# A change to a kernel

A Trainium2 kernel in raw Bass. Each change is traced through the code before it is run; then its result is given, and at the end why.

## The inputs

From the reference program:

~~~python
D_MODEL = 1024
BATCH = 1
SEQ = 256
DEPTH = 2
N_A_LAYERS = DEPTH // 2
N_B_LAYERS = DEPTH - N_A_LAYERS
PLE_DIM = 256
SSM_DIM = D_MODEL
SSM_GROUP_DIM = 16
SSM_GROUPS = SSM_DIM // SSM_GROUP_DIM
SSM_STATE = 64
SSM_CHUNK = 128
N_HEADS = 8
HEAD_DIM = 64
Q_BLOCK = 128
REL_BUCKETS = 32
REL_MAX_EXACT = REL_BUCKETS // 2
REL_MAX_DIST = 128
D_FF = 2816
CONV_WIDTH = 3
NEG_INF = -1e30
EPS = 1e-6
A_HEADS = 8
A_KV_HEADS = 2
A_WIDTH = A_HEADS * HEAD_DIM
A_KV_WIDTH = A_KV_HEADS * HEAD_DIM
IDX_HEADS = 4
IDX_DIM = 64
IDX_SCALE = (IDX_HEADS * IDX_DIM) ** -0.5
TOPK_MAX = 256
POOL_WINDOWS = (2, 4, 8, 16)
POOL_GROUP = 128
POOL_WIDTH = POOL_GROUP * len(POOL_WINDOWS)
EVEN_MIX_WIDTH = A_WIDTH + POOL_WIDTH
EVEN_IN_COLS = A_WIDTH + 2 * A_KV_WIDTH + IDX_HEADS * IDX_DIM + IDX_DIM + IDX_HEADS + POOL_WIDTH
C_HEADS = 16
C_WIDTH = C_HEADS * HEAD_DIM
D_FF_2 = -(-8 * D_MODEL // (3 * 256)) * 256
N_EVEN = (DEPTH + 1) // 2
N_ODD = DEPTH // 2
def setup_inputs(seed=0):
    out = dict(first_inputs(seed))
    for name, value in second_inputs(seed + 1).items():
        if name != "x":
            out[name + "_2"] = value
    return out
def setup_inputs(seed=0):
    import zlib
    import numpy as np
    out = dict(_drawn_inputs(seed))
    spreads = {}
    factors = {'ssm_norm': 3.835,
     'ssm_lambda_re': 8.0,
     'lambda_q1': 3.418,
     'lambda_k1': 4.62,
     'lambda_q2': 2.94,
     'lambda_k2': 4.326,
     'ple_norm': 3.691,
     'ev_q_norm_g_2': 8.0,
     'ev_k_norm_g_2': 8.0}
    for name, (base, spread) in spreads.items():
        noise = np.random.default_rng([zlib.crc32(name.encode()), seed]).standard_normal(out[name].shape)
        drawn = base * np.exp(spread * noise) if base else spread * noise
        out[name] = __import__('jax').numpy.asarray(drawn.astype(out[name].dtype))
    for name, factor in factors.items():
        out[name] = (out[name] * factor).astype(out[name].dtype)
    return out
~~~

## The kernel

This version passes the check below. Parts that the changes do not touch are left out, as marked.

~~~python
import math
from contextlib import ExitStack
import numpy as np
import concourse.bass as bass
from concourse import mybir
P = 128
D = 1024
T = 256
KT = D // P
TT = T // P
FF = 2816
STEPS = FF // (2 * P)
# ... lines 13 to 27 left out
STAGES = [("w_in", 4), ("glu", 8), ("ffn0", 3 * STEPS), ("ple0", 5), ("kvq", 12), ("wo", 4),
          ("ffn1", 3 * STEPS), ("ple1", 5), ("evin", 7), ("evout", 4), ("ffn2", 3 * STEPS),
          ("qkv", 12), ("out", 4), ("ffn3", 3 * STEPS)]
START, BANK, N_SLOTS, _u = {}, {}, 0, 0
for _name, _n in STAGES:
    START[_name], BANK[_name] = N_SLOTS, _u
    N_SLOTS += _n
    _u += {"ffn": 2 * STEPS, "ple": 4}.get(_name[:3], _n)
UNITS = ["s5", "ffn0", "ple0", "q", "kv", "diff", "ffn1", "ple1", "even", "mixed", "ffn2",
         "odd", "stick", "ffn3"]
UNIT = {n: i for i, n in enumerate(UNITS)}
SET = dict(s5=1, ffn0=0, ple0=0, q=1, kv=0, diff=1, ffn1=0, ple1=0, even=1, mixed=1,
           ffn2=0, odd=0, stick=1, ffn3=0)
GAINS = ["ssm", "ffn0", "ple0", "kv", "q", "ffn1", "ple1", "even", "ffn2", "odd", "ffn3"]
# ... lines 42 to 49 left out
MIX = 15264
# ... lines 51 to 84 left out
        self.sem, self.n, self.i, self.per = sem, 0, None, 0
# ... lines 86 to 110 left out
    def wait(self, name, k=1):
# ... lines 112 to 121 left out
def program(nc, a, out):
# ... lines 123 to 125 left out
    with ctx:
# ... lines 127 to 129 left out
        with nc.sbuf_tensor("s5_work", [P, 2, SPLIT, 2048], f32) as s5_work:
# ... lines 131 to 139 left out
        with nc.sbuf_tensor("mix_r", [P, MIX], f32r) as mix_r:
            pass
        mix = sb("mix", [P, MIX])
        with nc.sbuf_tensor("s5_cm", [P, 2, 2, PAIRS, 32], f32) as s5_cm:
# ... lines 144 to 158 left out
        def sem(name):
            if name not in sems:
                sems[name] = ctx.enter_context(nc.semaphore(name))
            return sems[name]
# ... lines 163 to 179 left out
        (s_cs, s_sn, s_in, s_k0, s_dg, s_tmat, s_prep, s_small, s_r) = carve(
            (PAIRS, P), (PAIRS, P), (2, 2, KT * P), (KT, P), (4, P), (P,), (3, PAIRS), (20, PAIRS), (4, P))
        def batches(v):
            return v.rearrange("p (n k a t) -> p n k a t", n=2, k=2, t=P)
        s_z, s_m = batches(s5_work[:, 0, 2]), batches(s5_work[:, 1, 2])
        s_pc, s_ps = batches(s5_work[:, 0, 0]), batches(s5_work[:, 1, 0])
        def flat(v):
            return v.rearrange("p a b -> p (a b)")
        def halves(v, n=32):
            return v.rearrange("p (k a b) -> p k a b", k=2, b=n)
        s_cc = [halves(flat(s_cs)[:, i:i + 1024], GDIM) for i in (2048, 3072)]
        s_cn, s_t0 = (halves(flat(s_sn)[:, i:i + 1024], GDIM) for i in (2048, 3072))
        s_t1, s_bn = (halves(s5_work[:, 0, 1, i:i + 1024], GDIM) for i in (0, 1024))
        s_bt, s_abn = halves(ring[:, 5]), halves(s5_work[:, 0, 0, 0:1024], GDIM)
        s_craw = halves(flat(s_cs)[:, 2048:4096])
        ssm_x = s5_work[:, 1, 1].rearrange("p (k t) -> p k t", k=KT)
        s_y = s5_work[:, 0, 1].rearrange("p (k t) -> p k t", k=KT)
        s_dg_late = s5_work[:, 1, 1, 0:512].rearrange("p (j t) -> p j t", j=4)
        s_ab = s_in[:, 0].rearrange("p k (a b) -> p k a b", b=32)
        def own(v, h):
            return v[STATE * h:STATE * h + STATE], slice(GDIM * h, GDIM * h + GDIM)
        def y_bank(m):
            return side[:, m % 2, 0:T]
        def skip(m):
            return s_dg[:, m] if m < 4 else s_dg_late[:, m - 4]
        (f_u, f_c, f_gg, f_h, f_pe) = carve((4, 258), (4, T), (2, T), (2, T), (4, T))
        gate_ps, val_ps, h_ps = side[:, 0, 0:T], side[:, 1, 0:T], side[:, 1, T:2 * T]
        (d_k, d_q, d_v, d_bias, d_tmp, d_sq, d_l, d_a, d_at, d_st, d_half) = carve(
            (KT, T), (KT, T), (TT, D), (HEADS, T), (3, 2 * T), (2, 2 * T), (2, 2 * T), (2, T),
            (2, 2 * T), (64,), (P,))
        at = KT * T * 2 + TT * D + HEADS * T + 12 * T + 8 * T + 64 + P
        d_row = d_a.rearrange("p a b -> p (a b)")[0:HEADS, 0:384]
        d_oh = d_sq.rearrange("p a b -> p (a b)")[0:33, 0:384 + HEADS]
        (e_v, e_k, e_q, e_l, e_a, e_at, e_mask, e_st, e_causal, e_pl, e_tmp, e_sq, e_half, e_w, e_rel, e_m8, e_cnt,
         e_pw, e_u, e_pa, e_pb) = carve(
            (TT, P), (T,), (4, T), (2, 2 * T), (2, 2 * T), (4, 2 * T), (2, T), (64,), (2, T), (3, T), (3, 2 * T),
            (2, 2 * T), (P,), (TT, 4), (T,), (8,), (4, T), (4, P), (4, 16 + T), (4, 16 + T), (4, 16 + T))
        e_room = (TT * P + 5 * T + 16 * T + 2 * T + 64)
        e_pwn = e_at[:, 0].rearrange("p (g d) -> p g d", g=4)
        (k_k, k_q, k_v, k_mask, k_tri, k_z, k_t, k_b, k_a) = carve(
            (KT, T), (KT, T), (TT, D), (384,), (P,), (3, 768), (2, 768), (2, 768), (2, 768))
        at = 2 * KT * T + TT * D + 384 + P + 5 * 768
        k_lo = [mix_r[:, at + 768 * i:at + 768 * i + 768] for i in range(2)]
# ... lines 223 to 235 stand in the diff
                   START["evout"] + 3: mix_r[:, e_room + 4240:e_room + 6288]}
        def weights_hi(s):
            return last_hi[s] if s in last_hi else w_hi[:, s % SPLIT]
        def weights_lo(s):
            return last_lo[s] if s in last_lo else w_lo[:, s % SPLIT]
        def head_bank(h):
            return acc[:, h - 6] if h >= 6 else aux[h % 2]
        def head_normed(h):
            return sq[:, h] if h < 4 else head_bank(h)[:, 0:T]
        def glu_bank(m):
            return up[m % 4] if m % 4 < 2 else acc[:, m % 4 - 2].rearrange("p (a t) -> p a t", a=2)
        def heads(v):
            return v.rearrange("p (e q) -> p e q", e=2)
        def by_parity(v):
            return v.rearrange("p (j s) -> p s j", s=2)
        def split(v):
            return v.rearrange("p (s j) -> p s j", s=2)
        def hi(name):
            return opnd[SET[name]][:, 0]
        def lo(name):
            return opnd[SET[name]][:, 1]
        block = ctx.enter_context(nc.Block())
        @block.sync
        def _(sp):
            def load(r, slot):
                sp.dma_start(ring[:, r], a["stream"][slot].rearrange("a p n -> (a p) n")).then_inc(ring_full[r], 16)
            sp.dma_start(par[:], a["par"]).then_inc(dma["par"], 16)
            sp.dma_start(x[:], a["x"]).then_inc(dma["x"], 16)
            sp.dma_start(s_in[:, 1], a["s5_b"].rearrange("p r m t -> p r (m t)")).then_inc(dma["s5_mat"], 16)
            load(0, slice(0, 1))
            sp.dma_start(s_craw, a["s5_c"]).then_inc(dma["s5_c"], 16)
            for s in range(1, RING - 1):
                load(s, slice(s, s + 1))
            sp.wait_ge(sem("k0_ps"), 1)
            load(RING - 1, slice(RING - 1, RING))
            def steady(first, turns):
                with sp.Fori(0, turns) as i:
                    for r in range(RING):
                        sp.wait_ge(sem("w_ready"), i * RING + (first - RING + r + 1))
                        load(r, bass.ds(i * RING + (first + r), 1))
            def listed(first, end):
                for s in range(first, end):
                    sp.wait_ge(sem("w_ready"), s - RING + 1)
# ... lines 279 to 290 left out
            steady(done, (N_SLOTS - done) // RING)
            listed(N_SLOTS // RING * RING, N_SLOTS)
# ... lines 293 to 298 left out
        def _(pool):
            c = Counts(pool, sem)
            def low_part(s, k=0):
                c.wait("w_hi_ready")
                if s == START["evout"] + 1:
# ... lines 304 to 333 left out
                c.up(nc.gpsimd.tensor_tensor(z[:, 1], z[:, 1], m[:, 0], ALU.subtract), "s5_sum")
            first = START["glu"] + 4
            c.wait("w_hi_ready", first - START["glu"] - 2)
            c.wait("w_ready", first)
            low_part(first)
            borders = {START[f] + 2: u for f, u in (("ffn0", "ffn0"), ("ple0", "ple0"), ("kvq", "q"), ("ffn1", "ffn1"),
                                                    ("ple1", "ple1"), ("evin", "even"), ("ffn2", "ffn2"),
                                                    ("qkv", "odd"), ("ffn3", "ffn3"))}
            def low_parts(first, end):
                cuts = [first] + [s for s in sorted(borders) if first < s < end] + [end]
                for a, b in zip(cuts, cuts[1:]):
                    if a in borders:
                        pool.wait_ge(sem("lo_ready"), KT * (UNIT[borders[a]] + 1))
                    steady(a, b)
            def steady(first, end):
                if end - first < 2 * RING:
                    for s in range(first, end):
                        low_part(s)
                    return
                turns = (end - first) // RING
                with pool.Fori(0, turns) as i:
                    c.enter(i, w_hi_ready=RING, w_ready=RING)
                    for k in range(RING):
                        low_part(first, k)
                    c.leave(turns)
                for s in range(first + turns * RING, end):
                    low_part(s)
            def by_vector(k):
                c.wait("w_hi_ready", k)
                c.wait("w_ready", k)
            low_parts(START["glu"] + SPLIT + 2, START["kvq"] + 3)
            by_vector(1)
            low_parts(START["kvq"] + 4, START["wo"] + 2)
            by_vector(2)
            low_parts(START["ffn1"], START["evout"])
            c.wait("pool_in", 2)
            src, dst = e_u, e_pb
            for g in range(4):
                wdt = 2 ** g
                c.up_and_wait(nc.gpsimd.tensor_tensor(dst[:, g:, 16:], src[:, g:, 16:], src[:, g:, 16 - wdt:16 + T - wdt],
                                                      ALU.add), "pool_step")
                src, dst = dst, e_pa if g % 2 == 0 else e_pb
            pool.wait_ge(dma["causal"], 48)
# ... lines 377 to 383 stand in the diff
            A = nc.scalar.activation
            ahead = [START["glu"] + 2]
            def high_part(s, i=None):
                dyn = 0 if i is None else i
                act.wait_ge(ring_full[s % RING], dyn * 16 + 16 * (s // RING + 1))
                if s == START["glu"] + 2:
                    act.wait_ge(sem("s5_p"), 3 * 4)
                elif s == START["glu"] + 3:
                    act.wait_ge(sem("s5_prod"), 2 * KT)
                elif s == START["glu"] + 4:
                    act.wait_ge(sem("s5_p"), 3 * KT)
                elif s == START["wo"] + 2:
                    act.wait_ge(sem("qk_ready"), len(DIFF_NORMED))
                elif s == START["wo"] + 3:
                    act.wait_ge(sem("diff_scores"), HEADS)
                elif s == START["evout"] + 1:
                    act.wait_ge(sem("qk_ready"), 8 + 2)
# ... lines 401 to 406 stand in the diff
                    act.wait_ge(sem("z_ps"), 8)
                elif s in (START["ple0"] + 4, START["ple1"] + 4):
                    act.wait_ge(sem("mm_done"), s - 5)
                elif s in (START["ffn1"], START["ffn3"]):
                    act.wait_ge(sem("mm_done"), s - 3)
                elif s >= START["glu"] + SPLIT:
                    if s == START["glu"] + 2 * SPLIT:
                        act.wait_ge(sem("lo_ready"), KT * (UNIT["s5"] + 1))
                    act.wait_ge(sem("mm_done"), dyn * RING + (s - SPLIT + 1))
                c.up(A(weights_hi(s), ring[:, s % RING], ACT.Copy), "w_hi_ready")
            def high_parts_to(s):
                while ahead[0] <= min(s, N_SLOTS - 1):
                    high_part(ahead[0])
                    ahead[0] += 1
            def new_operand(name, squares=True):
                for m in range(KT):
                    c.up(A(hi(name)[:, m], x[:, m], ACT.Copy, scale=gain(name, m)), "hi_ready")
                    if squares:
                        c.up(A(sq[:, m], x[:, m], ACT.Square), "sq_ready")
            def root_tables():
                nc.scalar.preload_act_table_set("natural_log_exp_and_others")
            def rms(tokens=False, folded=True):
                c.wait("ssq")
                if folded:
                    c.up(A(rstd[:], aux[1][:, 0:T], ACT.Copy), "ssq_sb")
                    c.wait("ssq_all")
                c.up_and_wait(A(rstd[:], aux[1][:, 0:T], ACT.Ln, scale=1.0 / ((QUAD if folded else 1) * D), bias=eps),
                              "act_step")
                c.up(A(rstd[:], rstd[:], ACT.Exp, scale=-0.5), "rstd")
                if tokens:
                    c.wait("tok_ps")
                    c.up(A(tok[:, 2:4], aux[0][:, 0:2], ACT.Copy), "rstd_tok")
            act.dma_start(s_prep, a["s5_par"]).then_inc(dma["s5_par"], 16)
            act.dma_start(s_tmat, a["tmat"]).then_inc(dma["s5_t"], 16)
            act.wait_ge(dma["s5_par"], 16)
            w = s_small
            c.up(A(w[:, 0], s_prep[:, 2], ACT.Exp), "dt")
            c.wait("s5_mu")
            c.up(A(w[:, 8], w[:, 1], ACT.Exp), "mag")
            c.up(A(w[:, 9], w[:, 1], ACT.Exp, scale=2.0), "mag")
            c.wait("s5_turn")
            c.up(A(w[:, 6], w[:, 4], ACT.Sin, scale=TWO_PI), "s5_sc")
            c.up(A(w[:, 7], w[:, 4], ACT.Sin, scale=TWO_PI / 2), "s5_sc")
# ... lines 450 to 543 left out
            high_parts_to(START["glu"] + 2)
# ... lines 545 to 547 left out
            high_parts_to(START["glu"] + 3)
            s5_act(6)
            s5_act(7)
            high_parts_to(START["glu"] + 4)
# ... lines 552 to 555 left out
            for m in range(KT):
                s = START["glu"] + m
                high_parts_to(s + 2)
# ... lines 559 to 562 left out
                if m == KT - 1:
                    root_tables()
                    high_parts_to(s + 3)
                operand_tile("ffn0", m)
            def ffn(l, end):
# ... lines 568 to 573 left out
                def slot(k, i=None):
                    if i is None:
                        high_parts_to(S + k + 3)
# ... lines 577 to 581 left out
                high_parts_to(S + 2)
# ... lines 583 to 594 left out
                if end:
                    root_tables()
                    high_parts_to(S + 34)
# ... lines 598 to 603 left out
            def ple(l, end):
                S = START[f"ple{l}"]
                high_parts_to(S + 4)
                rms()
                for g in range(3):
# ... lines 609 to 611 left out
                    high_parts_to(S + g + 4)
# ... lines 613 to 620 left out
                high_parts_to(S + 7)
            def residual(name, S, lead=2, groups=range(4)):
                for j, g in enumerate(groups):
                    for m in (2 * g, 2 * g + 1):
                        high_parts_to(S + j + (lead if j == 0 else 3 if j == 3 else min(lead, 3)))
# ... lines 626 to 638 left out
            ffn(0, "ple0")
# ... lines 640 to 643 left out
            high_parts_to(S + 2)
# ... lines 645 to 665 left out
            for t in range(2, DIFF_HALVES):
# ... lines 667 to 684 left out
                if t % 2 == 0 and 4 <= t < 24:
                    high_parts_to(S + t // 2 + 2)
                if t == 23:
                    high_parts_to(S + 15)
# ... lines 689 to 694 left out
            residual("ffn1", START["wo"], lead=4, groups=WO_DONE)
            act.dma_start(f_pe[:, 0:2], a["p1"]).then_inc(dma["pe1"], 16)
            pe_operand(1)
            ffn(1, "ple1")
            ple(1, "even")
            S = START["evin"]
            high_parts_to(S + 2)
# ... lines 702 to 721 left out
            def even_probs_copy(n):
                h, qb = n // 2, n % 2
                c.wait("at_ps")
                if h >= 2:
                    act.wait_ge(sem("pv"), h - 1)
# ... lines 727 to 729 left out
                    c.up(A(dst, src, ACT.Copy), "at_sb")
            def even_scaled(n):
                c.wait("sum_inv")
                e = 1
                nk, b = P * (n % 2 + 1), n % 2
                L = e_l[:, b].rearrange("p (c k) -> p c k", c=2)[:, e, 0:nk]
                c.up(A(e_a[:, b].rearrange("p (c k) -> p c k", c=2)[:, e, 0:nk], L, ACT.Copy,
                       scale=e_st[:, 48 + 2 * b + e:49 + 2 * b + e]), "probs_e1")
            high_parts_to(S + 3)
            even_square(0)
            high_parts_to(S + 4)
            even_root(0)
            index_relu(0)
            high_parts_to(S + 5)
            index_relu(1)
            act.wait_ge(dma["causal"], 48)
            c.up(A(e_pwn, e_pw, ACT.Copy, scale=-1.0), "pool_neg")
            high_parts_to(S + 7)
            even_square(1)
            even_root(1)
            even_square(2)
            for n in range(EVEN_STEPS):
                if 2 <= n < 10:
                    even_probs_copy(n - 2)
                if 2 <= n <= 8:
                    even_scaled(n - 1)
                if n < 8:
                    softmax_exp(n, e_l, e_st)
                if n == 0:
                    high_parts_to(S + 8)
                if n == 1:
                    even_scaled(0)
                    c.wait("pool_ps")
                    for m in range(4):
                        c.up(A(hi("mixed")[:, 4 + m], up[(BANK["evout"] + m // 2) % 2][:, m % 2], ACT.Copy,
                               scale=pcol("pscale", m, 1)), "hi_ready")
                    even_root(2)
                    high_parts_to(S + 9)
                if n >= 5 and n % 2:
                    h = (n - 5) // 2
                    c.wait("pv")
                    c.up(A(hi("mixed")[:, h], aux[h % 2][:, 0:T], ACT.Copy), "hi_ready")
                if n == 3:
# ... lines 773 to 778 stand in the diff
            high_parts_to(S + 2)
            c.wait("mix_free")
            act.dma_start(k_mask, a["stickmask"]).then_inc(dma["stickmask"], 16)
            act.dma_start(k_tri, a["tri"]).then_inc(dma["stickmask"], 16)
            rms(True)
            for t in range(STICK_HALVES):
                if t == 5:
                    act.wait_ge(dma["stickmask"], 32)
                    c.up(A(k_tri_r, k_tri, ACT.Copy), "sum_ones")
                    c.up(A(k_ones_r, ones, ACT.Copy), "sum_ones")
                def high_sums(p):
                    c.wait("brk")
                    if p:
                        c.wait("remain")
                    c.up(A(k_hi, k_b[:, p % 2], ACT.Copy), "brk_hi")
                last = stick_pair(t - 3) is not None
                if stick_pair(t - 2) is not None and not last:
                    high_sums(stick_pair(t - 2))
                if t % 2 == 0 and t < 24:
                    high_parts_to(S + t // 2 + 2)
                p = stick_pair(t - 1)
                if p is not None:
                    c.wait("z_sb")
                    if p >= 2:
                        act.wait_ge(sem("brk"), p - 1)
                    b = k_t[:, p % 2]
                    c.up_and_wait(A(b, k_z[:, p % 3], ACT.Abs), "act_step")
                    c.up_and_wait(A(b, b, ACT.Exp, scale=-1.0), "act_step")
                p = stick_pair(t - 3)
                if p is not None:
                    c.wait("log_a")
                    if p >= 2:
                        c.wait("stick_pv")
                    c.up(A(k_a[:, p % 2], k_z[:, p % 3], ACT.Exp), "a_sb")
                p = stick_pair(t - 1)
                if p is not None:
                    b = k_t[:, p % 2]
                    c.up(A(b, b, ACT.Ln, bias=1.0), "log1p")
                if stick_pair(t - 2) is not None and last:
                    high_sums(stick_pair(t - 2))
                if t == 25:
                    high_parts_to(S + 14)
                p = stick_pair(t - 4)
# ... lines 822 to 824 left out
                if t == 27:
                    high_parts_to(S + 15)
# ... lines 827 to 829 left out
        def _(dve):
# ... lines 831 to 834 left out
            def low_tile(name, m):
                c.wait("hi_ready")
                c.up(V.scalar_tensor_tensor(lo(name)[:, m], x[:, m], gain(name, m), hi(name)[:, m].bitcast(f32),
                                            ALU.mult, ALU.subtract), "lo_ready")
# ... lines 839 to 964 left out
            def s5_low(m):
                c.wait("hi_ready")
                c.up(TTo(lo("s5")[:, m], s_y[:, m], hi("s5")[:, m].bitcast(f32), ALU.subtract), "lo_ready")
# ... lines 968 to 1119 left out
            ffn(0, "ple0")
# ... lines 1121 to 1142 left out
            def low_half(s):
                dve.wait_ge(sem("w_ready"), s)
                dve.wait_ge(sem("w_hi_ready"), s - START["glu"] - 1)
                c.up(TTo(weights_lo(s), ring[:, s % RING], weights_hi(s).bitcast(f32), ALU.subtract), "w_ready")
# ... lines 1147 to 1169 left out
            for t in range(2, DIFF_HALVES):
# ... lines 1171 to 1183 left out
                if t == 4:
                    low_half(S + 3)
                if t == 24:
                    low_half(START["wo"] + 2)
# ... lines 1188 to 1190 left out
                if t == 25:
                    low_half(START["wo"] + 3)
                for h in heads_at(DIFF_OUT, t):
                    dve.wait_ge(sem("o_norm"), h + 1)
                    c.wait("hi_ready")
                    c.up(V.scalar_tensor_tensor(lo("diff")[:, h], head_normed(h), sub_g, hi("diff")[:, h].bitcast(f32),
                                                ALU.mult, ALU.subtract), "lo_ready")
            residual("ffn1", START["wo"], BANK["wo"], {2: acc[:, 3], 3: acc[:, 2]}, WO_DONE)
            pe_operand()
            ffn(1, "ple1")
# ... lines 1201 to 1250 left out
                c.wait("scores")
                if n >= 2:
                    dve.wait_ge(sem("probs_e1"), n - 1)
                c.up_and_wait(V.scalar_tensor_tensor(L, acc[:, 0:2, 0:nk], HD ** -0.5,
                                                     mask.unsqueeze(1).broadcast_to([P, 2, nk]), ALU.mult, ALU.add),
                              "scores_read")
                c.up(V.tensor_reduce(e_st[:, 40 + 2 * b:42 + 2 * b], L, AX.X, ALU.max, negate=True), "neg_max")
            def even_probs(n):
                nk, b = P * (n % 2 + 1), n % 2
                L = e_l[:, b].rearrange("p (c k) -> p c k", c=2)[:, 0, 0:nk]
                c.wait("exps", 2)
                r = e_st[:, 48 + 2 * b:50 + 2 * b]
                c.up_and_wait(V.reciprocal(r, e_st[:, 44 + 2 * b:46 + 2 * b]), "sum_inv")
                if n >= 2:
                    c.wait("at_ps")
                c.up_and_wait(V.tensor_scalar(e_a[:, b, 0:nk], L, r[:, 0:1], None, ALU.mult), "probs")
            raw(0, 1)
            step(V.tensor_copy(e_pl[:, 0], e_tmp[:, 0, T:2 * T]))
            for b in (e_u, e_pa, e_pb):
                step(V.memset(b[:, :, 0:16], 0.0))
            dve.wait_ge(sem("mm_done"), S + 3)
            over_rms(e_pl[:, 1:3], (u0 + 2) % 2)
            c.tell("idx_ready")
            dve.wait_ge(dma["causal"], 48)
            index(0, {-1: lambda: even_normed(0), 2: lambda: pooled_slot(0)})
            index(1, {0: lambda: pooled_slot(1), 4: lambda: raw(1, 5)})
            even_normed(1)
            raw(2, 6)
            for n in range(EVEN_STEPS):
                if n < 8:
                    even_logits(n)
                if n == 2:
                    c.wait("hi_ready", 4)
                    for m in range(4):
                        c.up(V.scalar_tensor_tensor(lo("mixed")[:, 4 + m], up[(BANK["evout"] + m // 2) % 2][:, m % 2],
                                                    pcol("pscale", m, 1), hi("mixed")[:, 4 + m].bitcast(f32),
                                                    ALU.mult, ALU.subtract), "lo_ready")
                if 1 <= n <= 8:
                    even_probs(n - 1)
                if n == 2:
                    even_normed(2)
                if n >= 6 and n % 2 == 0:
                    h = (n - 6) // 2
# ... lines 1294 to 1299 stand in the diff
            S, u0 = START["qkv"], BANK["qkv"]
            c.wait("rstd_tok")
            c.wait("rstd")
            def stick_projection(i):
                kind, g, u = STICK_ORDER[i][0], int(STICK_ORDER[i][1]), (u0 + i) % 2
                if kind == "v":
                    values(S + i, u, k_v[:, :, g * 256:(g + 1) * 256], 256)
                    c.tell("up_free")
                else:
                    dve.wait_ge(sem("mm_done"), S + i + 1)
                    over_rms((k_k if kind == "k" else k_q)[:, 2 * g:2 * g + 2], u)
                c.tell("stick_qkv")
            def break_log(p):
                c.wait("log1p")
                c.up(V.scalar_tensor_tensor(k_b[:, p % 2], k_z[:, p % 3], 0.0, k_t[:, p % 2], ALU.max, ALU.add), "brk")
            dve.wait_ge(dma["stickmask"], 32)
            mask = k_mask.unsqueeze(1).broadcast_to([P, 2, 384])
            for t in range(STICK_HALVES):
                if t % 2 == 0 and 2 <= t < 24:
                    stick_projection(t // 2 - 1)
                if t == 24:
                    break_log(stick_pair(t - 2))
                p = stick_pair(t - 1)
                if p is not None:
                    c.wait("z_ps")
                    if p >= 3:
                        c.wait("a_sb")
                    c.up_and_wait(V.scalar_tensor_tensor(heads(k_z[:, p % 3]), acc[:, 0:2, 0:384], HD ** -0.5, mask,
                                                         ALU.mult, ALU.add), "z_sb")
                p = stick_pair(t - 3)
                if p is not None:
                    c.wait("remain")
                    z = heads(k_z[:, p % 3])
                    sums = (acc[:, 2].rearrange("p (e q) -> p e q", e=2),
                            acc[:, 3, 0:T].rearrange("p (e q) -> p e q", e=2))
                    step(V.tensor_tensor(z[:, :, 0:T], z[:, :, 0:T], sums[0], ALU.subtract))
                    c.up(V.tensor_tensor(z[:, :, T:T + P], z[:, :, T:T + P], sums[1], ALU.subtract), "log_a")
                p = stick_pair(t - 2)
                if p is not None:
                    if t != 24:
                        break_log(p)
                    c.wait("brk_hi")
                    c.up(V.tensor_tensor(k_lo[p % 2], k_b[:, p % 2], k_hi.bitcast(f32), ALU.subtract), "brk_lo")
# ... lines 1343 to 1345 left out
                if p is not None:
                    c.wait("hi_ready")
                    c.up(V.tensor_tensor(lo("stick")[:, p], aux[p % 2][:, 0:T], hi("stick")[:, p].bitcast(f32),
                                         ALU.subtract), "lo_ready")
# ... lines 1350 to 1352 left out
        def _(pe):
# ... lines 1354 to 1389 left out
            def up_slot(name, s, i=None, fresh=False, sums=False, fold=False, tokens=0, order=range(KT)):
# ... lines 1391 to 1393 left out
                for j, k in enumerate(order):
                    if fresh:
                        c.wait("hi_ready")
                        c.wait("lo_ready")
# ... lines 1398 to 1410 left out
            def slot_part(name, s, o, ks, fresh=True, order=range(KT)):
                w_h, w_l = weights_hi(s), weights_lo(s)
                for k in ks:
                    if fresh:
                        c.wait("hi_ready")
                        c.wait("lo_ready")
                    for m in range(2):
                        w = slice((2 * k + m) * P, (2 * k + m + 1) * P)
                        ins = three(o[:, m], w_h[:, w], w_l[:, w], hi(name)[:, k], lo(name)[:, k],
                                    k == order[0] and m == 0, k == order[-1])
                if ks[-1] == order[-1]:
                    c.up(ins, "mm_done")
            def token_slot(name, s, fresh=False, fold=False, tokens=0):
                slot_ready(s)
                o = bank()
                b = s % SPLIT
                for k in range(KT):
                    if fresh:
                        c.wait("hi_ready")
                        c.wait("lo_ready")
                    for t in range(TT):
                        w = slice(2 * k * P, (2 * k + 2) * P)
                        q = slice(t * P, (t + 1) * P)
                        ins = three(o[:, t], hi(name)[:, k, q], lo(name)[:, k, q], w_hi[:, b, w], w_lo[:, b, w],
                                    k == 0 and t == 0, k == KT - 1)
                    if fresh and k == KT // 2 - 1:
                        square_sums(0)
                    between(k, fold, tokens)
                c.up(ins, "mm_done")
                if fresh:
                    square_sums(1)
            def down_tile(s, ops, m, k, first, last):
                b, w = s % SPLIT, slice((8 * k + m) * P, (8 * k + m + 1) * P)
                return three(acc[:, m // 2, (m % 2) * T:(m % 2) * T + T], w_hi[:, b, w], w_lo[:, b, w],
                             opnd[1][:, 0, ops + k], opnd[1][:, 1, ops + k],
                             first and k == 0 and m % 2 == 0, last and k == 1)
            def down_slot(s, ops, first, last, i=None, added=None):
                slot_ready(s, i)
                for m in range(KT):
                    if added is not None and m % 2 == 0:
                        pe.wait_ge(sem("x_ready"), added + m + 2)
                    for k in range(2):
                        ins = down_tile(s, ops, m, k, first, last)
                return ins
# ... lines 1455 to 1466 stand in the diff
            pe.wait_ge(dma["par"], 16)
            S = START["w_in"]
            def whole_part(s, o, ks, fresh=False):
                for k in ks:
                    if fresh:
                        c.wait("ssm_ready")
                    for m in range(2):
                        ins = MM(o[:, m], ring[:, s, (2 * k + m) * P:(2 * k + m + 1) * P], ssm_x[:, k],
                                 start=(k == 0 and m == 0), stop=(k == KT - 1), skip_group_check=True)
                if ks[-1] == KT - 1:
                    c.up(ins, "mm_done")
            def whole_bank(s):
                pe.wait_ge(ring_full[s], 16)
                return bank()
            front, rest = range(KT // 2), range(KT // 2, KT)
            def s5_transposed(src, name):
                for r in range(2):
                    for m in range(KT):
                        o = acc[:, 2 * r + m // 4, (m % 4) * P:(m % 4) * P + P]
                        ins = nc.tensor.transpose(o, src(r, m), ident)
                    c.up(ins, name)
            for m in range(24):
                nc.tensor.transpose(acc[:, 0, (m % 4) * P:(m % 4) * P + P], ones, ident)
            pe.wait_ge(dma["s5_mat"], 16)
            s5_transposed(lambda r, m: s_in[:, 1, r, m * P:(m + 1) * P], "s5_bt_ps")
            c.wait("lam_prod")
            c.up(MM(aux[0][:, T:T + 2], ones, tok[:, 0:2], start=True, stop=True), "lam_sum")
            o = whole_bank(S)
            whole_part(S, o, range(KT), fresh=True)
            for m in range(KT):
                c.wait("sq_ready")
                ins = MM(aux[1][:, 0:T], ones, sq[:, m], start=(m == 0), stop=(m == KT - 1), skip_group_check=True)
            c.up(ins, "ssq")
            c.wait("s5_ab", 2)
            pe.wait_ge(sem("s5_bn"), 2)
            s5_transposed(lambda r, m: s_ab[:, r, 4 * m:4 * m + 4].rearrange("p a b -> p (a b)"), "s5_ab_ps")
            def s5_k0():
                c.wait("lam_exp")
                c.wait("s5_cm", 2)
                c.wait("s5_bt", 2)
                for m in range(KT):
                    for r in range(2):
                        for q in range(4):
# ... lines 1510 to 1655 left out
            def diff_half(i, half, o):
                b, kind = (S + i) % SPLIT, DIFF_ORDER[i][0]
                name = "q" if kind == "q" else "kv"
                for k in range(4 * half, 4 * half + 4):
                    if DIFF_ORDER[i] in ("q0", "k0"):
                        c.wait("hi_ready")
                        c.wait("lo_ready")
# ... lines 1663 to 1713 left out
            wo = START["wo"]
# ... lines 1715 to 1726 left out
            for t in range(DIFF_HALVES):
# ... lines 1728 to 1734 left out
                for g, ks in fill.get(t, []):
                    if ks[0] == 0:
                        banks[g] = begin_slot(wo + g) if g < 2 else spare_bank(wo + g, g)
                    slot_part("diff", wo + g, banks[g], ks, fresh=(g == (1 if ks == rest else 0)))
# ... lines 1739 to 1782 left out
                c.wait("scores_read" if n else "idx_read")
                for e in range(2):
                    r = slice(HD * e, HD * e + HD)
                    ins = MM(acc[:, e, 0:P * (qb + 1)], e_q[r, h, qb * P:(qb + 1) * P],
                             e_k[r, 0:P * (qb + 1)], start=True, stop=True)
                c.up(ins, "scores")
            def even_transposes(n):
                c.wait("probs")
                c.wait("probs_e1")
                if n:
                    c.wait("at_sb", 2)
                for e in range(2):
                    for k in range(n % 2 + 1):
                        ins = nc.tensor.transpose(acc[:, 2, e * T + k * P:e * T + k * P + P],
                                                  e_a[:, n % 2, e * T + k * P:e * T + (k + 1) * P], ident)
                c.up(ins, "at_ps")
            def even_values(h):
                pe.wait_ge(sem("at_sb"), 4 * (h + 1))
                if h == 0:
                    pe.wait_ge(sem("qk_ready"), 8 + 3)
                if h >= 2:
                    pe.wait_ge(sem("hi_ready"), KT * UNIT["mixed"] + 4 + h - 1)
                    pe.wait_ge(sem("lo_ready"), KT * UNIT["mixed"] + 4 + h - 1)
                for e in range(2):
                    v = aux[h % 2][HD * e:HD * e + HD]
                    at = e_at[:, 2 * (h % 2) + e]
                    MM(v[:, 0:T], e_v[:, 0, HD * e:HD * e + HD], at[:, 0:T], start=True, stop=False,
                       tile_position=(0, HD * e), skip_group_check=True)
                    ins = MM(v[:, P:T], e_v[:, 1, HD * e:HD * e + HD], at[:, T + P:2 * T], start=False, stop=True,
                             tile_position=(0, HD * e), skip_group_check=True)
                c.up(ins, "pv")
            out = START["evout"]
            fill = {3: [(0, [4, 5, 6, 7])], 4: [(1, [4, 5])], 5: [(1, [6, 7])], 6: [(2, [4, 5])], 7: [(2, [6, 7])]}
            late = {8: [(0, [0]), (1, [0]), (2, [0])], 9: [(3, [4, 5, 6, 7])], 10: [(0, [1]), (1, [1]), (2, [1])],
                    11: [(0, [2]), (1, [2]), (2, [2])], 12: [(0, [3]), (1, [3]), (2, [3]), (3, [0, 1, 2, 3])]}
            banks = {}
            def pool_part(weights, v, first):
                for m in range(4):
                    ins = MM(banks[m // 2][:, m % 2], weights[:, m], v(m), start=(first and m % 2 == 0), stop=not first,
                             skip_group_check=True)
                return ins
            def out_parts(parts):
                for g, ks in parts:
# ... lines 1826 to 1832 stand in the diff
                                pe.wait_ge(sem("scores_read"), 8)
                            banks[g] = acc[:, 3 if g == 2 else 0].rearrange("p (a t) -> p a t", a=2)
                    slot_part("mixed", out + g, banks[g], ks, fresh=(g == 0), order=MIXED_ORDER)
            for n in range(EVEN_STEPS):
                if n < 8:
                    even_scores(n)
                if n == 0:
                    banks = {0: bank(), 1: bank()}
                    pe.wait_ge(sem("pool_in"), 2)
                    c.wait("pool_neg")
                    pool_part(e_pwn, lambda m: e_u[:, m, 16:], True)
                if n == 1:
                    even_stats(2)
                    c.wait("pooled", 4)
                    c.up(pool_part(e_pw, lambda m: e_cnt[:, m], False), "pool_ps")
                out_parts(fill.get(n, []))
                if 2 <= n < 10:
                    even_transposes(n - 2)
                if 4 <= n <= 10 and n % 2 == 0:
                    even_values((n - 4) // 2)
                out_parts(late.get(n, []))
            ffn(2, "ffn2")
            S = START["qkv"]
            assert used[0] == BANK["qkv"]
            def stick_half(i, half, o, pair=None):
                b, token = (S + i) % SPLIT, STICK_ORDER[i][0] == "v"
                for k in range(4 * half, 4 * half + 4):
                    if i == 0:
                        c.wait("hi_ready")
                        c.wait("lo_ready")
                    for m in range(2):
                        first, last = k == 0 and m == 0, k == KT - 1
                        if token:
                            w = slice(2 * k * P, (2 * k + 2) * P)
                            q = slice(m * P, (m + 1) * P)
                            ins = three(o[:, m], hi("odd")[:, k, q], lo("odd")[:, k, q], w_hi[:, b, w], w_lo[:, b, w],
                                        first, last)
                        else:
                            w = slice((2 * k + m) * P, (2 * k + m + 1) * P)
                            ins = three(o[:, m], w_hi[:, b, w], w_lo[:, b, w], hi("odd")[:, k], lo("odd")[:, k],
                                        first, last)
                    between(k, i == 1, 2 if i == 1 else 0)
                    if pair is not None and k == 4 * half:
# ... lines 1876 to 1906 left out
            def stick_values(p):
                c.wait("a_sb")
                pe.wait_ge(sem("stick_qkv"), 1 + STICK_ORDER.index(f"v{p // 2}"))
                if p >= 2:
                    pe.wait_ge(sem("lo_ready"), KT * UNIT["stick"] + p - 1)
# ... lines 1912 to 1929 left out
            for t in range(STICK_HALVES):
# ... lines 1931 to 1935 left out
                elif stick_pair(t - 3) is not None:
# ... lines 1937 to 1966 left out
def _stream(i):
# ... lines 1968 to 1995 left out
    assert len(s) == N_SLOTS
# ... lines 1997 to 2067 left out
~~~

## The check

Each version is built for the chip and then run in the instruction-level simulator with its race detector on. The run must end, and the outputs must be finite and agree with the reference within bounds. A version can fail by a data race, a semaphore race, a deadlock, NaN or inf, wrong values, a read of memory that it has not written, or a refusal by the build. The simulator fills memory that was never written with NaN and refuses most reads of bytes that still belong to an earlier tile. The race detector takes semaphore waits and drains, with what follows from them, as order. Queue order serves between TensorE's matmuls and transposes, except in the row-tile case below; on another engine it does not order a compute instruction's write after an earlier compute instruction's read, whatever the distance. It also counts as data races, when nothing orders them, two engines on one PSUM bank and 32-partition quadrant, reads included; two matmuls from different row tiles of one tiling mode into one bank and quadrant; and two Pool instructions in which different Q7 cores both read or both write the same 16 partitions, the cores being counted from each operand's start partition. A wait on an engine's compute instruction covers its earlier compute instructions. Most reads of SBUF or PSUM bytes last written under another tensor's name are refused, padding included.

## Change 1, to the kernel above

~~~diff
--- before.py
+++ after.py
@@ -223,13 +223,15 @@
         at += 4 * 768
         k_hi, k_tri_r, k_ones_r = mix_r[:, at:at + 768], mix_r[:, at + 768:at + 768 + P], mix_r[:, at + 768 + P:at + 768 + 2 * P]
         assert at + 768 + 2 * P <= MIX
-        last_hi = {START["wo"] + 2: mix_r[:, 8192:10240],
+        last_hi = {START["ffn2"] + 1: mix_r[:, 0:2048],
+                   START["wo"] + 2: mix_r[:, 8192:10240],
                    START["ple0"] + 4: mix_r[:, 8192:10240], START["ple1"] + 4: mix_r[:, 8192:10240],
                    START["glu"] + 2: mix_r[:, 0:2048], START["glu"] + 3: mix_r[:, 10240:12288],
                    START["out"] + 3: mix_r[:, 0:2048],
                    START["wo"] + 3: mix_r[:, 0:2048], START["evout"] + 1: mix_r[:, e_room:e_room + 2048],
                    START["evout"] + 3: mix_r[:, e_room + 2048:e_room + 4096]}
-        last_lo = {START["ple0"] + 4: mix_r[:, 10240:12288], START["ple1"] + 4: mix_r[:, 10240:12288],
+        last_lo = {START["ffn2"] + 1: mix_r[:, 2568:4616],
+                   START["ple0"] + 4: mix_r[:, 10240:12288], START["ple1"] + 4: mix_r[:, 10240:12288],
                    START["glu"] + 2: mix_r[:, 4096:6144], START["glu"] + 3: mix_r[:, 6144:8192],
                    START["out"] + 3: mix_r[:, 2048:4096],
                    START["wo"] + 3: mix_r[:, 6144:8192], START["evout"] + 1: mix_r[:, e_room + 6992:e_room + 9040],
@@ -377,7 +379,9 @@
             for g in range(4):
                 c.up(nc.gpsimd.tensor_tensor(e_cnt[:, g], e_cnt[:, g], (e_pa if g % 2 else e_pb)[:, g, 16:], ALU.mult),
                      "pooled")
-            low_parts(START["evout"], N_SLOTS)
+            low_parts(START["evout"], START["ffn2"] + 1)
+            by_vector(1)
+            low_parts(START["ffn2"] + 2, N_SLOTS)
         @block.scalar
         def _(act):
             c = Counts(act, sem)
@@ -401,6 +405,8 @@
                 elif s == START["evout"] + 3:
                     act.wait_ge(sem("pool_ps"), 1)
                     act.wait_ge(sem("qk_ready"), 8 + 3)
+                elif s == START["ffn2"] + 1:
+                    act.wait_ge(sem("pv"), 4)
                 elif s == START["ffn2"]:
                     act.wait_ge(sem("mm_done"), START["evout"])
                 elif s == START["out"] + 3:
@@ -773,6 +779,7 @@
                     high_parts_to(S + 10)
                 if n == 5:
                     high_parts_to(S + 11)
+            high_parts_to(START["ffn2"] + 1)
             residual("ffn2", START["evout"], lead=3)
             ffn(2, "odd")
             S = START["qkv"]
@@ -1294,6 +1301,7 @@
                     c.wait("hi_ready")
                     c.up(V.tensor_tensor(lo("mixed")[:, h], aux[h % 2][:, 0:T], hi("mixed")[:, h].bitcast(f32),
                                          ALU.subtract), "lo_ready")
+            low_half(START["ffn2"] + 1)
             residual("ffn2", START["evout"], BANK["evout"], {2: acc[:, 3], 3: acc[:, 0]})
             ffn(2, "odd")
             c.tell("mix_free")
@@ -1455,12 +1463,11 @@
             def last_down_slot(s, ops):
                 slot_ready(s)
                 c.wait("h_ready")
-                for m in range(KT // 2):
+                for m in range(KT):
                     down_tile(s, ops, m, 0, False, True)
                 c.wait("h_ready")
                 for m in range(KT):
-                    for k in range(1 if m < KT // 2 else 0, 2):
-                        ins = down_tile(s, ops, m, k, False, True)
+                    ins = down_tile(s, ops, m, 1, False, True)
                     if m % 2 and m < KT - 1:
                         c.up(ins, "acc_bank")
                 c.up(ins, "mm_done")
@@ -1826,7 +1833,8 @@
                     if ks[0] == 4:
                         slot_ready(out + g)
                         if g < 2:
-                            pe.wait_ge(sem("lo_ready"), KT * UNIT["mixed"] + 2 * g + 2)
+                            if g:
+                                pe.wait_ge(sem("lo_ready"), KT * UNIT["mixed"] + 4)
                         else:
                             used[0] += 1
                             if g == 3:
~~~

### Trace

1. The diff in order.
   - `last_hi`/`last_lo`: slot `START["ffn2"] + 1` moves to `mix_r[:, 0:2048]` and `mix_r[:, 2568:4616]`.
   - Pool: the final `low_parts` is cut, with `by_vector(1)` in the middle.
   - Scalar `high_part`: this slot now waits `pv >= 4`.
   - Scalar: `high_parts_to(START["ffn2"] + 1)` before `residual("ffn2", ...)`.
   - Vector: `low_half(START["ffn2"] + 1)` before its residual.
   - TensorE `last_down_slot`: all eight k=0 tiles, then all eight k=1 tiles, into `acc`.
   - TensorE `out_parts`: the `lo_ready` wait goes for g=0; g=1 keeps `KT * UNIT["mixed"] + 4`.

2. Slot numbers. STEPS = 11, so evin = 104, evout = 111, ffn2 = 115, qkv = 148 and N_SLOTS = 197. The moved slot is 116. The split between `first = START["glu"] + 4` and `START["glu"] + SPLIT + 2` fits SPLIT = 3. Slot 116 would use buffer 2, last used by 113 (evout+2).

3. Does the high part overwrite live data? In the even layout e_v, e_k and e_q fill 0:1536, e_l is 1536:2560, e_a is 2560:3584 and e_at is 3584:5632. The high part covers e_v, e_k, e_q and `e_l[:, 0]`. The fourth `pv` comes from `even_values(3)`. That follows `even_transposes(7)`, which waits for the eighth `probs` and `probs_e1`. The last Scalar and Vector reads of e_l are therefore ordered before the write, as are the TensorE reads of e_q, e_k and e_v. Closed by `act.wait_ge(sem("pv"), 4)`.

4. Does the low part overwrite e_a or e_at too early? `low_half` waits `w_hi_ready >= 116 - 4 - 1 = 111`. The high counts start at slot 6, so slot 116 is count 111. That increment follows `pv` 4, hence every transpose and value matmul. Closed by the same chain.

5. Are the `w_ready` increments in order? Vector waits `w_ready >= 116`, which is Pool's low part of 115. Pool then executes `by_vector(1)` and waits for 117 before doing slot 117. The border at `START["ffn2"] + 2` is 117, which is the first slot of the new `low_parts` call, so `if a in borders` still fires. The piece 117 to 150 is the one formed before. No wait can be met by a different increment.

6. Is there a cycle? Scalar issues slot 115 at n=5. It needs `mm_done >= 111`, satisfied before evout. Pool can do its low part. Scalar has consumed all four `pv` by n=11, ahead of slot 116. Vector reaches `low_half` after its n=12 operand part, so TensorE's last evout parts are not held up. No cycle shows.

7. Does anything in ffn2 write these bytes while TensorE reads slot 116? The f_ layout gives f_u 0:1032, f_c 1032:2056, f_gg 2056:2568 and f_h 2568:3080. The new ranges avoid f_gg. Whether f_u or f_c is written before slot 116 finishes stands in left-out lines of `ffn`, and so does the body of `up_slot`. Neither is judged here.

8. `last_down_slot`. Before, tiles m = 0..3 had k=0 ahead of the second `h_ready`, and m = 4..7 had both after it. Now all k=0 tiles use `ops + 0` after the first `h_ready`, and k=1 tiles follow the second. Each tile still gets both products once, with `first` False. `acc_bank` is raised after m = 1, 3, 5, when bank m//2 has all its tiles. Later matmuls go to other banks. The counts stay at three `acc_bank` and one `mm_done`. This part is sound.

9. The removed wait. At n=0 TensorE sets `banks = {0: bank(), 1: bank()}` and `pool_part` fills `banks[m // 2][:, m % 2]`. Pool tiles m=0 and m=1 are thus the two halves of bank 0, and m=2, 3 those of bank 1. Scalar and Vector read them as `up[(BANK["evout"] + m // 2) % 2][:, m % 2]`. The same `banks[0]` is the output of evout slot g=0.

10. What orders the first g=0 matmul at n=3 after Vector's reads? The old line waited `KT * UNIT["mixed"] + 2`: both m=0 and m=1 read out. Now `slot_part(..., fresh=(g == 0), ...)` waits one `hi_ready` and one `lo_ready` before k=4. With UNIT["mixed"] = 9 that is `lo_ready >= 73`, where the old wait was 74. After 73, only Vector's m=0 read is known to be finished.

11. The k=4 part then runs `for m in range(2)`, with `three(o[:, m], ...)`. It writes `banks[0][:, 0]` with the start flag and then `banks[0][:, 1]`. Meanwhile Vector at n=2 executes `V.scalar_tensor_tensor(lo("mixed")[:, 4 + m], up[...][:, m % 2], ...)` for m=1, reading `banks[0][:, 1]`, whose `lo_ready` is count 74. The Trainium skill's page "PSUM — Partial Sum Buffer" says two engines on one bank and quadrant at once collide, even at disjoint columns. So even the m=0 matmul conflicts with the m=1 read.

12. Could another wait cover it? Vector's order at n=2 is `even_logits(2)`, the four low tiles, `even_probs(1)`, then `even_normed(2)`.
    - `even_scores(3)` waits the third `scores_read`, raised in `even_logits(2)`, before the low tiles.
    - `even_transposes(0)`, at TensorE's n=2, needs the first `probs`, raised at Vector's n=1; `even_transposes(1)` comes after `out_parts(fill...)` at n=3.
    - The `hi_ready` wait concerns Scalar's reads. Vector waits all four of those before its low tiles, but that orders Scalar before Vector, not Vector's m=1 read before TensorE.
    - `slot_ready(out)` concerns weights 111, made by Scalar and Pool, whose printed waits do not rest on these low tiles; its body is left out.

    The `lo_ready` wait for k=5 comes only after both k=4 writes have been issued. Nothing printed orders the m=1 read before the k=4 writes.

13. Is g=1 affected? It keeps `+ 4`, so m=2 and m=3 are both read before bank 1 is overwritten. Only g=0 loses its protection.

14. Ranking. The unordered pair of step 11 comes at evout n=3, before slot 116's weights are written or the ffn2 code runs. The missing edge exists on every schedule, and Vector's m=1 instruction naturally follows right behind the very increment that releases TensorE. Stale or overwritten values could also follow in `lo("mixed")[:, 5]`, but the race detector should meet the bank access first. `last_down_slot` and the relocation's even-phase accesses hold. The forecast is a data race between TensorE's write and Vector's read of up bank 0.

Verdict before the run: it fails with a data race (chance of passing: 6 in 100).

### Result

The version failed with a data race.

~~~text
PsumBankConflict: PSUM bank conflict (core 0): PE WRITE(up1) and the earlier DVE READ(up1) both use PSUM bank 5, partitions 0-31, and nothing orders them: the earlier instruction is DVE instruction #856 and engine PE is only synchronized with DVE instructions through #855.
Prior Instruction I-4788 : DVE TensorScalarPtr out=[dt.float32r@opnd1_set+3328:[[4096, 128], [1, 256]]] in=[dt.float32@up1_set+256:[[512, 128], [1, 256]], dt.float32@par_set+458:[[717, 128], [1, 1]], dt.float32@opnd1_set+1280:[[4096, 128], [1, 256]]] op0=AluOpType.mult reverse0=False op1=AluOpType.subtract reverse1=False apply_transpose=False is_tensor_scalar_addr=False is_scalar_tensor_tensor=True is_tensor_tensor_scan=False negate_second_output=False  update:S[lo_ready]++1
Current Instruction I-10160 :  PE Matmult wait:S[lo_ready]>=73 out=[dt.float32@up1_set:[[512, 128], [1, 256]]] in=[dt.float32r@opnd1_set+1024:[[4096, 128], [1, 256]], dt.float32r@w_hi_set+1024:[[6144, 128], [1, 128]]] start_tensor_calc=True stop_tensor_calc=False tile_size=(128, 128) tile_position=(0, 0) 
~~~

## Trying a fix

Steps 10 and 11 found this fault: the message's `lo_ready` >= 73 is the lone `fresh` wait, and DVE #856 is the m=1 read of `up1`, one past #855. TensorE must wait for count 74 before g=0; `out_parts` owns that edge, and g=1 still has its own.

~~~diff
--- before.py
+++ after.py
@@ -1834,6 +1834,5 @@
                         slot_ready(out + g)
                         if g < 2:
-                            if g:
-                                pe.wait_ge(sem("lo_ready"), KT * UNIT["mixed"] + 4)
+                            pe.wait_ge(sem("lo_ready"), KT * UNIT["mixed"] + 2 * g + 2)
                         else:
                             used[0] += 1
~~~

The wait is 74 for g=0 and 76 for g=1, so both Vector reads of each bank precede its overwrite. Vector raises these counts without needing the n=3 matmuls, so no cycle arises. The remaining risk is the moved slot 116: left-out lines of `ffn` may write `f_u` or its padding while TensorE still reads `mix_r[:, 0:2048]`, which the first fault would have hidden. Passing is moderately likely. Chance of passing: 66 in 100.

The patched version passed the check.

The run confirms that the restored wait for 74 removes the conflict, the wait for 76 having stood already; it was not run on a chip. This cures the fault and gives up only the removal of the g=0 wait, which returns in its earlier form. The forecast's worry about `f_u` rested on left-out lines of `ffn`; no fault showed there. Slot 116's move and the new `last_down_slot` passed together; neither was run without the other.

## Why change 1 failed

The deciding rule is the check's: two engines on one PSUM bank and 32-partition quadrant must be ordered, reads included. The Trainium skill's PSUM page states the same hazard for the hardware.

Before the change, `2 * g + 2` made TensorE wait until both halves of the bank had been read. On a chip, by that page, an overlap would end with status 1004 and wrong data read.

The trace in hindsight. Steps 10 and 11 decided it, and step 13 rightly confined the lost protection to g=0.

Step 14 is false in "Vector's read of up bank 0": BANK["evout"] is 87, so `banks[0]` is `up[1]`. Step 7 asks only "Whether f_u or f_c is written", yet by its own offsets the low range 2568:4616 also covers f_h at 2568:3080.

Steps 2, 3 and 7 rested partly on left-out lines (`SPLIT`, `carve`, the `ffn` body), and step 12 left `slot_ready` open. The failing run settles that nothing in it supplies the order. The patched version keeps the moved slot 116 and the new `last_down_slot` and passes, which settles those doubts for the simulator.

To carry over. When a wait before reuse of a PSUM bank is dropped because a per-tile wait follows, count how many readers of the whole bank that first per-tile wait covers; a reader on another engine that it does not cover still conflicts, even in the other half of the columns, where the two share a 32-partition quadrant and nothing else orders them.
